# A change to a kernel

A Trainium2 kernel in raw Bass. Each change is traced through the code before it is run; then its result is given, and at the end why.

## The inputs

From the reference program:

~~~python
D_MODEL = 1024
BATCH = 1
SEQ = 256
DEPTH = 2
SGU_CHUNK = 128
SGU_GROUPS = 4
SGU_WIDTH = 512
SGU_GROUP_W = SGU_WIDTH // SGU_GROUPS
SSM_WIDTH = 512
SSM_GROUP = 16
SSM_GROUPS = SSM_WIDTH // SSM_GROUP
SSM_STATE = 64
DT_MIN = 0.001
DT_MAX = 0.1
ATT_HEADS = 8
HEAD_DIM = 64
ATT_WIDTH = ATT_HEADS * HEAD_DIM
MOBA_BLOCK = 256
MOBA_TOPK = 3
Q_CHUNK = 128
N_BRANCH = 3
IN_COLS = 2 * SGU_WIDTH + SSM_WIDTH + 3 * ATT_WIDTH + N_BRANCH * D_MODEL
D_FF = -(-8 * D_MODEL // (3 * 256)) * 256
DN_ALPHA = (2 * DEPTH) ** 0.25
DN_BETA = (8 * DEPTH) ** -0.25
LN_EPS = 1e-5
NEG_INF = -1e30
DEPTH_2 = 1
CTX_LEN = 256
GRID_W = 64
H_M = 8
D_HM = 64
W_M = H_M * D_HM
H_R = 8
D_HR = 64
W_R = H_R * D_HR
MIX_W = W_M + W_R
W_LORA = 64
A_LORA = 64
G_LORA = 128
CONV_K = 3
CONV_CH = 2 * W_M + 3 * W_R
SECTION_WIDTHS = (W_M, W_M, W_R, W_R, W_R, W_M, W_M, 4 * H_M, W_LORA, W_LORA, A_LORA, G_LORA)
IN_COLS_2 = sum(SECTION_WIDTHS)
CHUNK = 64
N_GROUPS = 4
E_PER_GROUP = 8
def setup_inputs(seed=0):
    out = dict(first_inputs(seed))
    for name, value in second_inputs(seed + 1).items():
        if name != "x":
            out[name + "_2"] = value
    return out
def setup_inputs(seed=0):
    import zlib
    import numpy as np
    out = dict(_drawn_inputs(seed))
    spreads = {}
    factors = {'sgu_ln_g': 5.478,
     'sgu_ln_b': 7.02,
     'sgu_b': 4.491,
     'ssm_lambda_re': 64.0,
     'ssm_lambda_im': 28.896,
     'ssm_log_dt': 27.24,
     'ssm_b_re': 37.44,
     'ssm_b_im': 35.856,
     'ssm_c_re': 23.56,
     'ssm_c_im': 30.296,
     'glu_b': 25.149,
     'm_bias_i_2': 3.523,
     'm_norm_w_2': 3.095,
     'r_kk_2': 35.754,
     'r_ka_2': 3.331,
     'r_norm_w_2': 3.056,
     'r_norm_b_2': 14.485,
     'ln2_b_2': 2.823,
     'rt_g_b_2': 4.578,
     'rt_e_b_2': 12.711}
    for name, (base, spread) in spreads.items():
        noise = np.random.default_rng([zlib.crc32(name.encode()), seed]).standard_normal(out[name].shape)
        drawn = base * np.exp(spread * noise) if base else spread * noise
        out[name] = jnp.asarray(drawn.astype(out[name].dtype))
    for name, factor in factors.items():
        out[name] = (out[name] * factor).astype(out[name].dtype)
    return out
~~~

## The kernel

This version passes the check below. Parts that the changes do not touch are left out, as marked.

~~~python
import math
from contextlib import ExitStack
import numpy as np
import concourse.bass as bass
from concourse import mybir
ALU = mybir.AluOpType
ACT = mybir.ActivationFunctionType
AX_X = mybir.AxisListType.X
F32 = mybir.dt.float32
P = 128
D = 1024
DC = D // P
# ... lines 13 to 21 left out
HD = 64
# ... lines 23 to 31 left out
SLOT = 4096
# ... lines 33 to 36 left out
DMAS = {"w13": 2, "pair_in": 2, "one_in": 2}
PAIR_SLOTS = 4
# ... lines 39 to 46 left out
    keys = [("xT", 0), ("xT", 1), ("v", 0), ("xT", 2), ("xT", 3), ("v", 1)] + [("ssm", i) for i in range(2)]
# ... lines 48 to 88 left out
        self.at, base = {}, [0] * n
# ... lines 90 to 102 left out
    def value(self, key, it, ago=0):
# ... lines 104 to 107 left out
    def __init__(self, sem, base=0, it=0, per=0):
        self.sem, self.base, self.it, self.per, self.n = sem, base, it, per, 0
    def count(self):
        self.n += 1
        return self.it * self.per + (self.base + self.n)
# ... lines 113 to 115 left out
class Kit:
    def __init__(self, nc, ctx, phases, events):
# ... lines 118 to 121 left out
        pairs = [ph for ph in phases if ph.name in ("first", "pairs")]
        self.ring = Tickets(ring, lambda ph: ph.units, SLOTS)
        self.landings = Tickets(ring, lambda ph: ph.units, SLOTS, lambda ph, key: DMAS.get(key[0], 1))
        own = Tickets(pairs, lambda ph: ph.units, PAIR_SLOTS)
        self.ring.at |= {key: (SLOTS + b, first, per) for key, (b, first, per) in own.at.items()}
        own = Tickets(pairs, lambda ph: ph.units, PAIR_SLOTS, lambda ph, key: DMAS.get(key[0], 1))
        self.landings.at |= {key: (SLOTS + b, first, per) for key, (b, first, per) in own.at.items()}
        sem = lambda name: ctx.enter_context(nc.semaphore(name))
# ... lines 130 to 135 left out
        self.sem = {name: sem(name) for name in events}
        self.psum = ctx.enter_context(nc.psum_tensor("psum", [P, BANKS, BANK], F32))
        self.slot = ctx.enter_context(nc.sbuf_tensor("ring", [P, SLOTS, SLOT], F32))
    def bank(self, key):
        return self.psum[:, self.banks.at[key][0], :]
    def full(self, key):
        return self.used_up(self.closes[key]) if key in self.closes else self.bank_filled[self.banks.at[key][0]]
    def full_count(self, key, it=0, ago=0):
        if key in self.closes:
            return self.ring.value(self.closes[key], it, ago)[1] + 1
        return self.fills.value(key, it, ago)[1]
    def empty(self, key):
        return self.bank_drained[self.banks.at[key][0]]
    def empty_count(self, key, it=0):
        return self.banks.value(key, it)[1]
    def drained_count(self, key, it=0, ago=0):
        return self.banks.value(key, it, ago)[1] + 1
    def used_up(self, key):
        return self.slot_used[self.ring.at[key][0]]
    def free_count(self, key, it=0):
# ... lines 156 to 158 left out
    def landed_count(self, key, it=0):
# ... lines 160 to 165 left out
    def count(self, name, it=0, n=None):
        unit = 16 if name.startswith("dma_") else 1
        n = self.per[name] if n is None else n
        return it * (self.per[name] * unit) + n * unit
# ... lines 170 to 175 left out
def layer_sync(sp, K, A):
    with sp.Fori(0, DEPTH) as l:
        one = bass.ds(l, 1)
        def par(dst, src, name="dma_params"):
            sp.dma_start(dst, src).then_inc(K.sem[name], 16)
        rows = lambda a: a[one].rearrange("a (k p) n -> p (a k) n", p=P)
        src = {"glu_w": A["glu_w"], "w_a": A["w_branch_a"], "w_b": A["w_branch_b"], "w_c": A["w_branch_c"]}
# ... lines 183 to 239 left out
def layer_tensor(pe, K):
# ... lines 241 to 243 left out
    pairs = cols(T)
    with pe.Fori(0, DEPTH) as l:
# ... lines 246 to 287 left out
        bank = K.bank(("vec", 0))
# ... lines 289 to 292 left out
        bank = K.bank(("wT", 0))
# ... lines 294 to 357 left out
        def attend_scores(h):
# ... lines 359 to 365 left out
            two = [(K.bank(("sc", h + i)), slice(i * HD, i * HD + HD)) for i in range(2)]
# ... lines 367 to 462 left out
        for key in banks:
# ... lines 464 to 487 left out
def layer_scalar(act, K):
    with act.Fori(0, DEPTH) as l:
        def drain(key, dst, fn=ACT.Copy, src=lambda bank: bank, **kw):
            act.wait_ge(K.full(key), K.full_count(key, l))
            act.activation(dst, src(K.bank(key)), fn, **kw).then_inc(K.empty(key), 1)
        pairs = lambda bank: bank.rearrange("p (k n) -> p k n", k=2)
# ... lines 494 to 529 left out
        K.link_act = Chain(K.act_done, 0, l, ACT_LINKS)
# ... lines 531 to 584 left out
        link = Chain(K.pool_done, 0, l, POOL_LINKS)
# ... lines 586 to 634 left out
def layer_vector(dve, K):
    with dve.Fori(0, DEPTH) as l:
        link = Chain(K.dve_done, 0, l, 0)
        link.per = K.dve_links
        V, sv = K.vec, K.sv
        tt_op, ts_op = dve.tensor_tensor, dve.tensor_scalar
# ... lines 641 to 707 left out
        def stats(src, mv, st, n):
# ... lines 709 to 711 left out
            dve.sem_inc(link.sem, 1)
            link.count()
            dve.bn_aggr(mv, st[:, 0:n, :].rearrange("p a b -> p (a b)")).then_inc(link.sem, 1)
# ... lines 715 to 760 left out
        for n in range(HEADS):
# ... lines 762 to 774 left out
            ts_op(K.negmax[:, b, :], K.negmax[:, b, :], -HD ** -0.5, None, ALU.mult).then_inc(K.sem["neg_max"], 1)
# ... lines 776 to 787 left out
        pairs = lambda bank: bank.rearrange("p (k n) -> p k n", k=2)
        def gated(x, i):
# ... lines 790 to 794 left out
            tt_op(out, g, pairs(K.bank(("br", x, i))), ALU.mult).then_inc(K.empty(("br", x, i)), 1)
# ... lines 796 to 836 left out
        for c in range(FFN_UNITS):
            dve.wait_ge(K.empty(("f1", c)), K.drained_count(("f1", c), l))
            dve.wait_ge(K.full(("f3", c)), K.full_count(("f3", c), l))
            tt_op(K.hT[:, 2 * c:2 * c + 2, :], pairs(K.silu[:, c % 2, :]), pairs(K.bank(("f3", c))), ALU.mult).then_inc(K.empty(("f3", c)), 1)
# ... lines 841 to 844 left out
HH = 8
ZS = 2
Z0 = 32
CH = 64
HP = HH // 2
# ... lines 850 to 866 left out
def mid_groups():
    keys = [("bvec", 0)]
# ... lines 869 to 873 left out
    keys += [("rv", c) for c in range(4)] + [("rr", i) for i in range(2)] + [("mk", c) for c in range(4)]
    keys += [("ss", 0), ("ss", 1)] + [("mq", i) for i in range(2)]
    keys += [("mv", i) for i in range(SB)] + [("ss", 2), ("ss", 3)] + [("bs", i) for i in range(2)] + [("mo2", i) for i in range(2)]
    keys += [("gT", 0)]
# ... lines 878 to 884 stand in the diff
    closes = {("mod_row", i): ("ada", i) for i in range(4)} | {("late_row", i): ("ada", c) for i, c in enumerate(LATE)}
    closes |= {("lg", 0): ("w2in", 7)}
    return closes | {("rk", 3): ("w2in", 3), ("rv", 3): ("w2in", 4), ("rr", 1): ("w2in", 2), ("mk", 3): ("w2in", 1),
                     ("mq", 1): ("w2in", 0), ("mv", 3): ("w2in", 5), ("mo2", 1): ("w2in", 6)}
# ... lines 889 to 896 stand in the diff
                keys += [("mr", c, z), ("m", c, z), ("nr", c, z)]
# ... lines 898 to 905 stand in the diff
                keys += [("st", c - 1, z)]
        if c == CHUNKS:
# ... lines 908 to 916 stand in the diff
        keys += [("wu", c, z) for z in range(ZS)]
    return keys
# ... lines 919 to 921 left out
    keys = [(k, hp) for k in ("ym", "yv") for hp in range(HP)]
# ... lines 923 to 936 left out
    keys = [("xg1", 0), ("first", 0), ("first", 1), ("in1", 0), ("putT1", 0), ("hidT1", 0), ("down1", 0)]
# ... lines 938 to 941 left out
    keys = [("in", 0), ("xg", 0), ("xg", 1), ("hidT", 0), ("in", 1), ("down", 0), ("hidT", 1), ("putT", 0), ("down", 1)]
# ... lines 943 to 948 left out
MID_EVENTS = dict(
    dma_vec=17, dma_ctx=1, dma_lora=3, silu_c=2, mod=1, nrm_var=2, nrm_std=2, nrm=2, gate_x=1, gate_ln=1, gates_ready=1,
    rk_center=4, rv_center=4, rr_center=4, mk_center=4, mq_center=4, pick=1, gate_w=1, h_m_done=1,
    conv_mk=4, conv_mq=4, kap_sq=4, ss_root=4, kh=4, bonus_in=2, cum=8,
# ... lines 953 to 959 stand in the diff
    planned=1, chosen_at=1,
    x5_var=2, x5_std=2, x5=2,
# ... lines 962 to 1005 left out
def mid_tensor(pe, K):
    ident = K.ident
    def product(out, pairs_, last=None):
        for i, (a, b) in enumerate(pairs_):
            ins = pe.matmul(out, a, b, start=i == 0, stop=i == len(pairs_) - 1)
        if last:
            ins.then_inc(K.full(last), 1)
# ... lines 1013 to 1017 left out
        bank = K.bank(key)
# ... lines 1019 to 1031 left out
    bank = K.bank(("bvec", 0))
# ... lines 1033 to 1064 left out
    bank = K.bank(("lw", 0))
    product(bank, [(w[:, kc, 32:160], K.hsT[:, kc, :]) for kc in range(DC)], ("lw", 0))
    pe.wait_ge(K.empty(("la", 0)), K.empty_count(("la", 0)))
    bank = K.bank(("la", 0))
    product(bank[0:64, :], [(w[:, kc, 160:224], K.hsT[:, kc, :]) for kc in range(DC)], ("la", 0))
    pe.wait_ge(K.empty(("lg", 0)), K.empty_count(("lg", 0)))
    bank = K.bank(("lg", 0))
# ... lines 1072 to 1094 left out
        bank = K.bank(("al", c))
# ... lines 1096 to 1105 left out
        bank = K.bank(("gl", i))
# ... lines 1107 to 1122 left out
    for i in range(SB):
        pe.wait_ge(K.empty(("mv", i)), K.empty_count(("mv", i)))
        bank = K.bank(("mv", i))
# ... lines 1126 to 1130 left out
        bank = K.bank(("bs", i))
# ... lines 1132 to 1134 left out
    def late_row(i):
        strips(K.c_strip_2, ("late_row", i), ("ada", LATE[i]))
    def late_col(i):
        row, key = ("late_row", i), ("late_col", i)
# ... lines 1139 to 1143 left out
    bank = K.bank(("gT", 0))
    n = Z0 + HH
    for i in range(SB):
        ins = pe.transpose(bank[:, i * n:(i + 1) * n], K.g_row[0:n, i * P:(i + 1) * P], ident[0:n, 0:n])
# ... lines 1148 to 1150 left out
    for i in range(SB):
        pe.wait_ge(K.empty(("mv", i)), K.drained_count(("mv", i)))
    for h in range(HH):
        rows, c = slice((h % 2) * HD, (h % 2) * HD + HD), h // 2
        pe.wait_ge(K.empty(("bG", h)), K.empty_count(("bG", h)))
        bank = K.bank(("bG", h))
# ... lines 1157 to 1168 left out
        hp = h // 2
        pe.wait_ge(K.empty(("em", hp)), K.empty_count(("em", hp)))
        bank = K.bank(("em", hp))
# ... lines 1172 to 1175 left out
        ins.then_inc(K.full(("em", hp)), 1)
        late_row(hp)
        pe.wait_ge(K.empty(("num", hp)), K.empty_count(("num", hp)))
        pe.wait_ge(K.empty(("den", hp)), K.empty_count(("den", hp)))
        num, den = K.bank(("num", hp)), K.bank(("den", hp))
# ... lines 1181 to 1195 stand in the diff
    late_col(4)
    for i in (5, 6, 7):
        late_row(i)
# ... lines 1199 to 1202 left out
    for hp in range(HP):
        pe.wait_ge(K.sem[ready], K.count(ready, 0, hp + 1))
        pe.wait_ge(K.empty((mean, hp)), K.empty_count((mean, hp)))
        bank = K.bank((mean, hp))
        pe.matmul(bank[:, 0:T], K.head_mean, src[:, hp, :], start=True, stop=True).then_inc(K.full((mean, hp)), 1)
    for hp in range(HP):
        pe.wait_ge(K.sem[squared], K.count(squared, 0, hp + 1))
        pe.wait_ge(K.empty((var, hp)), K.empty_count((var, hp)))
        bank = K.bank((var, hp))
# ... lines 1212 to 1217 left out
def mid_scalar(act, K):
    link = Chain(K.act_done, K.act_base)
    def drain(key, dst, fn=ACT.Copy, n=BANK, parts=slice(None), src=lambda b: b, **kw):
# ... lines 1221 to 1223 left out
    bank = K.bank(("bvec", 0))
    act.activation(K.vec2, bank[:, 0:P], ACT.Copy)
    act.activation(K.taps, bank[:, P:P + 9 * CONV_CHUNKS].rearrange("p (t c) -> p t c", c=CONV_CHUNKS), ACT.Copy).then_inc(
# ... lines 1227 to 1232 left out
    act.activation(K.c_strip.rearrange("p k (r n) -> p k r n", n=2), K.c_col.unsqueeze(2).broadcast_to([P, DC, STRIP // 2, 2]),
                   ACT.Copy).then_inc(K.sem["silu_c"], 1)
# ... lines 1235 to 1259 left out
        ins = act.activation(K.row_t[r, :], K.row_t[r, :], ACT.Ln, bias=1.0)
# ... lines 1261 to 1264 left out
    def centre(name, i, base, dst, n):
        act.wait_ge(K.full((name, i)), K.full_count((name, i)))
        bank = K.bank((name, i))
        if n == 1:
            act.activation(dst[:, i, :], bank, ACT.Copy, scale=K.taps[:, 4, base + i:base + i + 1]).then_inc(K.sem[name + "_center"], 1)
# ... lines 1270 to 1300 left out
    for i in range(SB):
        drain(("mv", i), K.mv[:, i, :])
# ... lines 1303 to 1305 left out
    def late_row(i):
        drain(("late_row", i), K.ss_root[:, i % 2, :])
    def late_col(i):
        drain(("late_col", i), K.late_raw[:, i, :], n=2 * (BANK // P))
# ... lines 1310 to 1315 left out
    for hp in range(HP):
        for z in range(ZS):
            for hh in range(2):
                h = 2 * hp + hh
                if hp >= 1 and z == hh == 0:
                    act.wait_ge(K.full(("den", hp - 1)), K.full_count(("den", hp - 1)))
# ... lines 1322 to 1327 left out
                if z == 1:
                    act.wait_ge(K.sem["expo"], K.count("expo", 0, turn_m(hp, z, hh)))
                    act.sem_inc(K.empty(("bG", h)), 1)
        if hp >= 1:
            act.wait_ge(K.sem["h_m"], K.count("h_m", 0, hp))
        drain(("em", hp), K.guard, ACT.Exp)
        late_row(hp)
        drain(("den", hp), K.den_abs, ACT.Abs)
# ... lines 1336 to 1345 left out
    for hp in range(HP):
# ... lines 1347 to 1350 left out
    for hp in range(HP):
# ... lines 1352 to 1356 left out
    link = Chain(K.pool_done, K.pool_base)
# ... lines 1358 to 1372 left out
        at = 0 if z == 0 else CH - 1
# ... lines 1374 to 1385 left out
    for hp in range(HP):
# ... lines 1387 to 1393 left out
    K.pool_base = link.base + link.n
def modulation(dve, K, link, m, sums):
    at = VROWS["b_ada"][0] + 24 * m
# ... lines 1397 to 1400 left out
def mid_vector(dve, K):
    link = Chain(K.dve_done, K.dve_base)
    tt_op, ts_op, stt = dve.tensor_tensor, dve.tensor_scalar, dve.scalar_tensor_tensor
# ... lines 1404 to 1442 left out
        ins = dve.tensor_copy(K.gate_w[:, :, Z0 * k:Z0 * k + HH], w[:, :, lo:lo + HH])
    ins.then_inc(K.sem["gate_w"], 1)
    dve.wait_ge(K.full(("lif", 0)), K.full_count(("lif", 0)))
    bank = K.bank(("lif", 0))
# ... lines 1447 to 1449 left out
        ins = ts_op(K.lf_row[r, :], bank[f, :], K.bias_f[f, :], None, ALU.add)
# ... lines 1451 to 1474 left out
        ins = tt_op(K.neg_m[r, :], K.neg_G[r, :], b[r, T:], ALU.subtract)
# ... lines 1476 to 1480 left out
    def conv(name, key, dst, c, base, lat_only):
        dve.wait_ge(K.full(key), K.full_count(key))
        bank = K.bank(key)
# ... lines 1484 to 1487 left out
        last = None
        for dy, dx in conv_taps():
            w = K.taps[:, 3 * (dy + 1) + dx + 1, base + c:base + c + 1]
            for ctx in ((False,) if lat_only or dy else (False, True)):
                if last is not None:
                    last.then_inc(link.sem, 1)
# ... lines 1494 to 1500 left out
                last = stt(out=o, in0=i, scalar=w, in1=o, op0=ALU.mult, op1=ALU.add)
# ... lines 1502 to 1522 left out
    for c in range(4):
        conv("rv", ("rv", c), K.rv, c, 16, False).then_inc(K.empty(("rv", c)), 1)
        dve.wait_ge(K.empty(("rv", c)), K.drained_count(("rv", c)))
    for c in range(4):
        last = conv("rr", ("rr", c // 2), K.r_T, c, 8, True)
        if c % 2 == 0:
            last.then_inc(link.sem, 1)
            dve.wait_ge(link.sem, link.count())
        else:
            last.then_inc(K.empty(("rr", c // 2)), 1)
# ... lines 1533 to 1539 left out
    for c in range(4):
        last = conv("mk", ("mk", c), K.km, c, 4, False)
        last.then_inc(K.empty(("mk", c)), 1)
        dve.wait_ge(K.empty(("mk", c)), K.drained_count(("mk", c)))
    dve.sem_inc(K.sem["conv_mk"], 4)
# ... lines 1545 to 1558 left out
    for c in range(4):
        last = conv("mq", ("mq", c // 2), K.qm, c, 0, True)
        if c % 2 == 0:
            last.then_inc(link.sem, 1)
            dve.wait_ge(link.sem, link.count())
        else:
            last.then_inc(K.empty(("mq", c // 2)), 1)
    dve.wait_ge(K.empty(("mq", 1)), K.drained_count(("mq", 1)))
    dve.sem_inc(K.sem["conv_mq"], 4)
    key_norm(2)
    key_norm(3)
    for i in range(2):
        dve.wait_ge(K.full(("bs", i)), K.full_count(("bs", i)))
        bank = K.bank(("bs", i)).rearrange("p (k n) -> p k n", k=2)
        tt_op(K.bonus[:, 2 * i:2 * i + 2, :], bank, K.rv[:, 2 * i:2 * i + 2, T:], ALU.mult).then_inc(K.empty(("bs", i)), 1)
# ... lines 1574 to 1577 left out
    for hp in range(HP):
        for z in range(ZS):
            for hh in range(2):
                h = 2 * hp + hh
                dve.wait_ge(K.sem["masked"], K.count("masked", 0, turn_m(hp, z, hh)))
# ... lines 1583 to 1589 left out
                if z == 1:
                    dve.wait_ge(K.empty(("qk", h, 0)), K.drained_count(("qk", h, 0)))
                    dve.wait_ge(K.empty(("qk", h, 1)), K.drained_count(("qk", h, 1)))
                    dve.sem_inc(K.sem["weights_m"], 1)
                else:
                    ins.then_inc(K.sem["weights_m"], 1)
        dve.wait_ge(K.empty(("em", hp)), K.drained_count(("em", hp)))
        dve.wait_ge(K.empty(("den", hp)), K.drained_count(("den", hp)))
# ... lines 1598 to 1601 left out
        dve.wait_ge(K.full(("num", hp)), K.full_count(("num", hp)))
        tt_op(K.guard, K.den_abs, K.bank(("num", hp)), ALU.mult).then_inc(K.empty(("num", hp)), 1)
        dve.wait_ge(K.empty(("num", hp)), K.drained_count(("num", hp)))
# ... lines 1605 to 1607 left out
    for hp in range(HP):
        ts_op(K.mixed[:, hp, :], K.hn_c[:, hp, :], col("m_norm_w", hp), None, ALU.mult).then_inc(link.sem, 1)
        dve.wait_ge(link.sem, link.count())
        ins = tt_op(K.mixed[:, hp, :], K.mixed[:, hp, :], K.mixed_gate[:, hp, :], ALU.mult)
# ... lines 1612 to 1616 left out
    K.dve_base = link.base + link.n
def head_norm_vector(dve, K, link, mean, var, centred, src, normed):
    for hp in range(HP):
# ... lines 1620 to 1622 left out
        dve.sem_inc(K.sem[centred], 1)
    for hp in range(HP):
# ... lines 1625 to 1631 left out
def chunk_at(c, z):
    first = (c // LAT) * T
# ... lines 1634 to 1639 stand in the diff
    return bank[:, 0:HP * n * CH].rearrange("p (u n t) -> p u n t", u=HP, n=n)
# ... lines 1641 to 1646 stand in the diff
        for u in range(HP):
            for i, (a, b) in enumerate(terms):
                for r in HEAD_ROWS:
                    ins = pe.matmul(bank[r, u, :], a[r, u], b[r, u], start=i == 0, stop=i == len(terms) - 1)
        ins.then_inc(K.full(key), 1)
    def drained(*keys):
        for key in keys:
            pe.wait_ge(K.empty(key), K.drained_count(key))
# ... lines 1655 to 1686 stand in the diff
            for i, (a, b) in enumerate(((zt_now, z_now), (z_now, zt_now))):
                if i == 0 and n == LEVELS - 1:
                    continue
                for u in range(HP):
                    for r in HEAD_ROWS:
                        ins = pe.matmul(bank[r, u, i, :], a[r, u], b[r, u], start=True, stop=True)
# ... lines 1693 to 1713 stand in the diff
            each(("gr", c, z), 2, (t.wu[:, :, 0, :], t.own(c, RB, 2)))
        else:
# ... lines 1716 to 1726 stand in the diff
            terms = [(t.own(c, KT), vt), (t.own(c, BT), u0)]
# ... lines 1728 to 1733 stand in the diff
                inner(c, z)
# ... lines 1735 to 1741 stand in the diff
        if c == CHUNKS:
            break
        for n in range(1, LEVELS + 1):
# ... lines 1745 to 1750 stand in the diff
            solved(c, z)
def wkv_scalar(act, K):
# ... lines 1753 to 1759 stand in the diff
        cum = K.cum[:, z, :, at:at + CH]
        one = 1 if z == 0 else 0
        act.activation(t.p[:, c % 2, :, one:one + CH], cum, ACT.Exp, scale=-DECAY_SCALE)
        act.activation(t.p_inv, cum, ACT.Exp, scale=DECAY_SCALE).then_inc(K.sem["decay"], 1)
    def copy(key, dst, src):
        act.wait_ge(K.full(key), K.full_count(key))
        act.activation(dst, src, ACT.Copy).then_inc(K.empty(key), 1)
# ... lines 1767 to 1780 stand in the diff
                for z in range(ZS):
                    key = ("nv", c, z)
                    copy(key, K.wkv[z].own(c, NV), by_pair(K.bank(key), CH))
            if n in (2, 3) and c < CHUNKS - 1:
# ... lines 1785 to 1788 left out
def wkv_vector(dve, K):
    tt_op, stt = dve.tensor_tensor, dve.scalar_tensor_tensor
    spread = lambda a: a.unsqueeze(1).broadcast_to([P, HP, *a.shape[1:]])
    def hats(c, z):
        t, at = K.wkv[z], chunk_at(c, z)
        dve.wait_ge(K.sem["decay"], turn_of(c, z))
        p = t.p[:, c % 2]
        before, upto = (p[:, :, 0:CH], p[:, :, 1:CH + 1]) if z == 0 else (p[:, :, 1:CH + 1], p[:, :, 0:CH])
        kr = t.decayed(c, True)
        tt_op(kr[:, :, 0, :], K.kh[:, :, at:at + CH], before, ALU.mult)
        if c >= LAT:
            tt_op(kr[:, :, 1, :], K.r_T[:, :, at - T:at - T + CH], upto, ALU.mult)
        tt_op(t.kb, K.k_and_a[:, :, :, at:at + CH], t.p_inv.unsqueeze(1).broadcast_to([P, 2, HP, CH]), ALU.mult).then_inc(K.sem["hats"], 1)
    def inner(c, z):
        t, lat = K.wkv[z], c >= LAT
# ... lines 1804 to 1821 stand in the diff
        if c == CHUNKS - 1:
            out, add, n = t.gr[:, :, 0:1, :], t.r_and_one(c)[:, :, 0:1, :], 1
        elif c >= LAT:
# ... lines 1825 to 1827 left out
        tt_op(out, by_two(K.bank(key), n), add, ALU.add).then_inc(K.empty(key), 1)
    def outputs(c, z):
        t = K.wkv[z]
        if c >= LAT:
# ... lines 1832 to 1834 left out
            if c < LAT + LAT // 2:
                dve.tensor_copy(y, by_pair(K.bank(key), CH)).then_inc(K.empty(key), 1)
            else:
                before = ("y", 2 * LAT - 1 - (c - LAT), 1 - z)
                dve.wait_ge(K.empty(before), K.drained_count(before))
                tt_op(y, y, by_pair(K.bank(key), CH), ALU.add).then_inc(K.empty(key), 1)
        if c < CHUNKS - 1:
            key = ("st", c, z)
            last = t.p[:, c % 2, :, CH:CH + 1] if z == 0 else t.p[:, c % 2, :, 0:1]
# ... lines 1844 to 1856 stand in the diff
        for z in range(ZS):
            if c < CHUNKS:
# ... lines 1859 to 1874 left out
def wkv_tiles_gpsimd(pool, K):
    link = Chain(K.pool_done, K.pool_base)
# ... lines 1877 to 1881 left out
    pool.memset(K.masks.rearrange("p z n t -> p (z n t)"), 1.0).then_inc(link.sem, 1)
    pool.wait_ge(link.sem, link.count())
    pool.memset(K.one, 0.0).then_inc(link.sem, 1)
    pool.wait_ge(link.sem, link.count())
    for r in HEAD_ROWS:
# ... lines 1887 to 1893 left out
        pool.affine_select(out=K.one[r, :], in_=K.one[r, :], compare_op=ALU.not_equal, fill=1.0, base=0, pattern=[[-1, CH]],
                           channel_multiplier=1).then_inc(link.sem, 1)
# ... lines 1896 to 1903 stand in the diff
        pool.wait_ge(link.sem, link.count())
    K.pool_base = link.base + link.n
    pool.sem_inc(K.sem["wkv_tiles"], 1)
# ... lines 1907 to 1911 left out
        src = A["w_out_2"]
# ... lines 1913 to 1946 left out
        bank = K.bank(("out2", tt, hf))
# ... lines 1948 to 1962 left out
        bank = K.bank(("rt", tt))
# ... lines 1964 to 1992 left out
        ins = pe.matmul(out, K.earlier, K.chosen[:, tt, :], start=tt == 0, stop=True)
# ... lines 1994 to 2007 left out
def tail_scalar(act, K):
    def gate_rows(i):
# ... lines 2010 to 2015 left out
        for hf in range(2):
            act.wait_ge(K.full((name, hf)), K.full_count((name, hf)))
            act.activation(K.g_rows[:, i, hf * BANK:(hf + 1) * BANK], K.bank((name, hf)), ACT.Copy).then_inc(K.empty((name, hf)), 1)
# ... lines 2019 to 2039 left out
    for tt in range(TT):
        for hf in range(2):
# ... lines 2042 to 2044 left out
            act.activation(half, bank, ACT.Copy).then_inc(K.empty(("h2", tt, hf)), 1)
# ... lines 2046 to 2064 left out
def tail_vector(dve, K):
    link = Chain(K.dve_done, K.dve_base)
    tt_op, ts_op, stt = dve.tensor_tensor, dve.tensor_scalar, dve.scalar_tensor_tensor
    col = lambda name, i=0, n=1: K.vec2[:, VROWS[name][0] + i:VROWS[name][0] + i + n]
    for z in range(ZS):
        dve.wait_ge(K.empty(("y", CHUNKS - 1, z)), K.drained_count(("y", CHUNKS - 1, z)))
# ... lines 2071 to 2113 left out
    K.dve_base = link.base + link.n
def route(dve, K, link, tt):
    tt_op, ts_op, stt = dve.tensor_tensor, dve.tensor_scalar, dve.scalar_tensor_tensor
    dve.wait_ge(K.full(("rt", tt)), K.full_count(("rt", tt)))
    bank = K.bank(("rt", tt))
# ... lines 2119 to 2168 left out
    tt_op, ts_op, stt = dve.tensor_tensor, dve.tensor_scalar, dve.scalar_tensor_tensor
# ... lines 2170 to 2242 left out
    bank = K.bank(("xg1", 0))
# ... lines 2244 to 2256 left out
    bank = K.bank(("in1", 0))
    for kc in range(DC):
        pe.matmul(bank[0:PLACES, :], K.xg[:, kc, 0:PLACES], up[:, kc, :], start=kc == 0, stop=kc == DC - 1)
        ins = pe.matmul(bank[PLACES:P, :], K.xg[:, kc, 0:PLACES], gate[:, kc, :], start=kc == 0, stop=kc == DC - 1)
# ... lines 2261 to 2264 left out
        ins = pe.transpose(K.bank(("putT1", 0))[0:PLACES, tt * P:(tt + 1) * P], K.weight_at[:, tt, 0:PLACES], K.ident)
# ... lines 2266 to 2270 left out
        ins = pe.transpose(K.bank(("hidT1", 0))[:, kc * PLACES:(kc + 1) * PLACES], hid[:, kc, :], K.ident[0:PLACES, 0:PLACES])
# ... lines 2272 to 2276 left out
    bank = K.bank(("down1", 0))
# ... lines 2278 to 2344 left out
def pair_scalar(act, K):
# ... lines 2346 to 2360 left out
    with act.Fori(0, PAIRS) as i, act.If(i * 2 < blocks):
# ... lines 2362 to 2372 left out
        for q in range(2):
            act.wait_ge(K.full(("xg", q)), K.full_count(("xg", q), i))
            act.activation(K.xg[:, 4 * q:4 * q + 4, :], by_pair(K.bank(("xg", q))), ACT.Copy).then_inc(K.empty(("xg", q)), 1)
        hidden_turned(1)
        act.wait_ge(K.full(("putT", 0)), K.full_count(("putT", 0), i))
        act.activation(K.put_T.rearrange("p a b -> p (a b)"), K.bank(("putT", 0))[:, 0:T], ACT.Copy).then_inc(K.empty(("putT", 0)), 1)
# ... lines 2379 to 2381 left out
        ins = dve.tensor_scalar(K.hit[:, tt, 0, 0:n], slots, K.place[:, tt, 0:1], None, ALU.is_equal)
# ... lines 2383 to 2385 left out
        ins = dve.scalar_tensor_tensor(out=K.chosen_at[:, tt, 0:n], in0=slots, scalar=K.place[:, tt, 1:2], in1=K.hit[:, tt, 0, 0:n],
                                       op0=ALU.is_equal, op1=ALU.add)
# ... lines 2388 to 2397 left out
        ins = dve.tensor_tensor(K.weight_at[:, tt, 0:n], K.hit[:, tt, 1, 0:n], K.hit[:, tt, 2, 0:n], ALU.add)
# ... lines 2399 to 2407 left out
def pair_vector(dve, K):
    blocks = block_count(dve, K)
    link = Chain(K.place_done)
# ... lines 2411 to 2423 left out
    dve.sem_inc(K.empty(("in1", 0)), 1)
# ... lines 2425 to 2430 left out
    dve.sem_inc(K.empty(("down1", 0)), 1)
# ... lines 2432 to 2441 left out
    with dve.Fori(0, PAIRS) as i, dve.If(i * 2 < blocks):
        link = Chain(K.place_done, FIRST_LINKS, i, PLACE_LINKS)
        weigh(dve, K, link, 2 * PLACES, "weighted")
        def hidden(j):
# ... lines 2446 to 2449 left out
            dve.sem_inc(K.empty(("in", j)), 1)
        def out(j):
# ... lines 2452 to 2456 left out
            dve.sem_inc(K.empty(("down", j)), 1)
# ... lines 2458 to 2472 left out
        dve.sem_inc(link.sem, 1)
        link.count()
def finish_vector(dve, K):
    link = Chain(K.dve_done, K.dve_base)
# ... lines 2477 to 2492 left out
        self.sbuf, self.size, self.at, self.top = sbuf, size, 0, 0
# ... lines 2494 to 2504 left out
def layer_tiles(K, tile):
# ... lines 2506 to 2535 left out
    K.bbar_re, K.bbar_im = (h.rearrange("p a b -> p (a b)")[:, 0:ST * 32].rearrange("p (a b) -> p a b", a=ST)
                            for h in (K.h_re, K.h_im))
# ... lines 2538 to 2567 stand in the diff
    return a.rearrange("p (a b) -> p a b", a=n)
def second_tiles(K, tile):
    K.head_ones, K.head_mean, K.masks, K.one, K.vec2 = tile(P), tile(P), tile(2 * ZS, CH), tile(CH), tile(P)
# ... lines 2571 to 2585 left out
    rest = tile.at
# ... lines 2587 to 2609 left out
    K.pick = pick.rearrange("p (z h) n -> p z h n", z=ZS)
    K.go_on = split(flat(pick[:, 0:ZS * S_ALL // P, :]), ZS)
    K.gate_w = pick[:, ZS * S_ALL // P:, :]
# ... lines 2613 to 2620 stand in the diff
    K.chosen_at, K.weight_at, K.put_T, K.xg = tile(TT, P), tile(TT, P), tile(TT, P), tile(DC, P)
    K.p_silu = tile(2, D_EXPERT)
    assert tile.at <= tail
# ... lines 2624 to 2630 left out
    own = [tile(SLOT) for _ in range(2)]
# ... lines 2632 to 2637 left out
def constants(pool, K):
# ... lines 2639 to 2643 left out
    for credit in K.bank_drained + K.slot_used:
        pool.sem_inc(credit, 1)
# ... lines 2646 to 2649 left out
    pool.sem_inc(K.sem["params_free"], 1)
# ... lines 2651 to 2666 left out
def program(nc, A, out):
# ... lines 2668 to 2673 left out
    with ExitStack() as ctx:
# ... lines 2675 to 2725 left out
        def _(dve):
            for landed in (K.dma_x, K.dma_x_2):
                dve.wait_ge(landed, 16)
                dve.sem_inc(K.sem["x_in"], 2)
# ... lines 2730 to 2750 left out
~~~

## The check

Each version is built for the chip and then run in the instruction-level simulator with its race detector on. The run must end, and the outputs must be finite and agree with the reference within bounds. A version can fail by a data race, a semaphore race, a deadlock, NaN or inf, wrong values, a read of memory that it has not written, or a refusal by the build. The simulator fills memory that was never written with NaN and refuses most reads of bytes that still belong to an earlier tile.

## Change 1, to the kernel above

~~~diff
--- before.py
+++ after.py
@@ -878,7 +878,7 @@
     for h in range(HH):
         keys += [("bG", h), ("qk", h, 0), ("qk", h, 1)]
         if h % 2:
-            keys += [("em", h // 2), ("late_row", h // 2), ("num", h // 2), ("den", h // 2), ("late_col", h // 2)]
+            keys += [("em", h // 2), ("late_row", h // 2), ("den", h // 2), ("num", h // 2), ("late_col", h // 2)]
     keys += [("late_row", 4)] + [(k, hp) for k in ("hm", "hv") for hp in range(HP)] + [("late_col", 4)]
     return keys + [("late_row", 5), ("late_row", 6), ("late_col", 5), ("late_row", 7), ("late_col", 6), ("late_col", 7)]
 def mid_closes():
@@ -889,8 +889,9 @@
 LEVELS = 6
 CHUNKS = S_ALL // CH
 LAT = T // CH
+JOINED = range(2, LEVELS - 1)
 def wkv_groups():
-    keys = []
+    keys = [("vt", i) for i in range(CHUNKS // 2)]
     for c in range(CHUNKS + 1):
         for z in range(ZS):
             if c < CHUNKS:
@@ -898,8 +899,8 @@
             if c > 1:
                 keys += [("gr", c - 1, z)]
         for z in range(ZS):
-            if c < CHUNKS:
-                keys += [("t1", c, z), ("t2", c, z)]
+            if LAT <= c < CHUNKS:
+                keys += [("t1", c, z)]
             if c > LAT:
                 keys += [("y", c - 1, z)]
             if 0 < c < CHUNKS:
@@ -908,9 +909,11 @@
             break
         for n in range(1, LEVELS + 1):
             for z in range(ZS):
+                if n in JOINED:
+                    keys += [("pt", n, c, z)]
                 if n < LEVELS:
                     keys += [("pw", n, c, z)]
-                if n > 1:
+                if n > 1 and n not in JOINED:
                     keys += [("iv", n, c, z)]
             if n == 1:
                 keys += [("nv", c, z) for z in range(ZS)]
@@ -953,7 +956,8 @@
     expo=16, masked=16, weights_m=16, h_m=4, hm_sq=4, hm_nrm=4,
     hm_c=4, zeros=1, rows_clear=1, km=1, qm=1,
 )
-CHUNK_EVENTS = dict(wkv_tiles=1, decay=CHUNKS * ZS, hats=CHUNKS * ZS, inv_start=CHUNKS * ZS)
+CHUNK_EVENTS = dict(wkv_tiles=1, one_ready=1, decay=CHUNKS * ZS, hats=CHUNKS * ZS, inv_start=CHUNKS * ZS, strict=(CHUNKS + LAT) * ZS,
+                    pairs=LAT * ZS)
 TAIL_EVENTS = dict(
     y_ready=4, y_c=4, y_sq=4, y_nrm=4, mixed_r=4, diag=2, dma_ln3=2, dma_rt=4, dma_ln5=2,
     x3_var=2, x3_std=2, x3=2, x4_var=2, x4_std=2, x4=2, rt_exp=2, rt_e2=2, route=2,
@@ -1181,15 +1185,15 @@
         for z in range(ZS):
             cols = slice(z * T, (z + 1) * T)
             pe.wait_ge(K.sem["weights_m"], K.count("weights_m", 0, turn_m(hp, z, 1)))
-            for bank, lhs in ((num, lambda s, hh: K.mv[:, s, hh * HD:(hh + 1) * HD]), (den, lambda s, hh: K.ones[:, 0:HD])):
+            for bank, lhs in ((den, lambda s, hh: K.ones[:, 0:HD]), (num, lambda s, hh: K.mv[:, s, hh * HD:(hh + 1) * HD])):
                 for s in range(SB):
                     for hh in (h - 1, h):
                         out = slice((hh % 2) * HD, (hh % 2) * HD + HD)
                         ins = pe.matmul(bank[out, cols], lhs(s, hh), K.st[:, hh % 2, z, s, :], start=s == 0, stop=s == SB - 1)
-                if bank is num:
+                if bank is den:
                     a = ins
-        a.then_inc(K.full(("num", hp)), 1)
-        ins.then_inc(K.full(("den", hp)), 1)
+        a.then_inc(K.full(("den", hp)), 1)
+        ins.then_inc(K.full(("num", hp)), 1)
         late_col(hp)
     late_row(4)
     head_norm_tensor(pe, K, "hm", "hv", "h_m", "hm_sq", K.mixed[:, 0:4, :])
@@ -1634,6 +1638,10 @@
     return first + (c % LAT) * CH if z == 0 else first + T - CH - (c % LAT) * CH
 def turn_of(c, z):
     return c * ZS + z + 1
+def strict_of(c, z):
+    return 2 * turn_of(c, z) if c < LAT else turn_of(c, z) + LAT * ZS
+def grown_by(n, c, z):
+    return ("pw" if n in JOINED else "iv", n, c, z)
 def by_pair(bank, n=P):
     return bank[:, 0:HP * n].rearrange("p (u n) -> p u n", u=HP)
 def by_two(bank, n=2):
@@ -1641,6 +1649,9 @@
 HEAD_ROWS = [slice(h * HD, (h + 1) * HD) for h in range(2)]
 def wkv_tensor(pe, K):
     one = K.one
+    def values_at(c, z):
+        at = chunk_at(c, z)
+        return K.rv[:, :, at:at + CH]
     def each(key, n, *terms):
         pe.wait_ge(K.empty(key), K.empty_count(key))
         bank = by_pair(K.bank(key), n * CH)
@@ -1655,32 +1666,50 @@
     def inner(c, z):
         t, lat = K.wkv[z], c >= LAT
         pe.wait_ge(K.sem["hats"], turn_of(c, z))
-        kr = t.decayed(c, lat)
-        each(("mr", c, z), 2 if lat else 1, (t.b, kr))
-        each(("m", c, z), 1, (t.decayed(c, False)[:, :, 0, :], t.b))
-        each(("nr", c, z), 2 if lat else 1, (t.k, kr))
+        kr = t.decayed(c, True) if lat else t.decayed_and_one(c)
+        each(("mr", c, z), 2, (t.b, kr))
+        key = ("m", c, z)
+        pe.wait_ge(K.empty(key), K.empty_count(key))
+        bank = by_two(K.bank(key))
+        for u in range(HP):
+            for r in HEAD_ROWS:
+                ins = pe.matmul(bank[r, u], t.decayed(c, False)[r, u, 0, :], t.b_and_one(u)[r], start=True, stop=True)
+        ins.then_inc(K.full(key), 1)
+        each(("nr", c, z), 2, (t.k, kr))
     def turned(c, z):
-        t = K.wkv[z]
-        at = chunk_at(c, z)
-        v, kr = K.rv[:, :, at:at + CH], t.decayed(c, False)[:, :, 0, :]
-        for name, two in (("t1", (t.b, t.k)), ("t2", (v, kr))):
-            key = (name, c, z)
-            pe.wait_ge(K.empty(key), K.empty_count(key))
-            bank = by_two(K.bank(key))
-            for i, src in enumerate(two):
-                for u in range(HP):
-                    for r in HEAD_ROWS:
-                        ins = pe.matmul(bank[r, u, i, :], src[r, u, :], one[r, :], start=True, stop=True)
-            ins.then_inc(K.full(key), 1)
+        t, key = K.wkv[z], ("t1", c, z)
+        pe.wait_ge(K.empty(key), K.empty_count(key))
+        bank = by_two(K.bank(key))
+        for i, src in enumerate((t.b, t.k)):
+            for u in range(HP):
+                for r in HEAD_ROWS:
+                    ins = pe.matmul(bank[r, u, i, :], src[r, u, :], one[r, :], start=True, stop=True)
+        ins.then_inc(K.full(key), 1)
+    def values_turned(i):
+        key = ("vt", i)
+        pe.wait_ge(K.empty(key), K.empty_count(key))
+        bank = by_two(K.bank(key))
+        for j in range(2):
+            at = (2 * i + j) * CH
+            for u in range(HP):
+                for r in HEAD_ROWS:
+                    ins = pe.matmul(bank[r, u, j, :], K.rv[r, u, at:at + CH], one[r, :], start=True, stop=True)
+        ins.then_inc(K.full(key), 1)
     def level(n, c, z):
         t = K.wkv[z]
         now = t.powers(n - 1)
         z_now, zt_now = now[:, :, 0, :], now[:, :, 1, :]
         if n == 1:
-            drained(("mr", c, z), ("m", c, z))
+            if c >= LAT:
+                drained(("mr", c, z))
+            pe.wait_ge(K.sem["strict"], strict_of(c, z))
+        elif n - 1 in JOINED:
+            drained(("pt", n - 1, c, z), ("pw", n - 1, c, z))
         else:
             drained(("pw", n - 1, c, z))
-        if n < LEVELS:
+        if n in JOINED:
+            each(("pt", n, c, z), 1, (z_now, zt_now))
+        elif n < LEVELS:
             key = ("pw", n, c, z)
             pe.wait_ge(K.empty(key), K.empty_count(key))
             bank = by_two(K.bank(key))
@@ -1693,21 +1722,26 @@
             ins.then_inc(K.full(key), 1)
         if n == 2:
             pe.wait_ge(K.sem["inv_start"], turn_of(c, z))
-        elif n > 2:
+        elif n > 2 and n - 1 not in JOINED:
             drained(("iv", n - 1, c, z))
-        if n > 1:
+        if n in JOINED:
+            each(("pw", n, c, z), 2, (zt_now, t.power_and_inv(n - 1)))
+        elif n > 1:
             each(("iv", n, c, z), 1, (zt_now, t.inv))
     def values(c, z):
-        drained(("nr", c, z), ("t2", c, z))
+        if c >= LAT:
+            drained(("nr", c, z))
+        else:
+            pe.wait_ge(K.sem["pairs"], turn_of(c, z))
         t = K.wkv[z]
-        each(("nv", c, z), 1, (t.nk[:, :, 0, :], t.own(c, VT)))
+        each(("nv", c, z), 1, (t.nk[:, :, 0, :], values_at(c, z)))
     def solved(c, z):
         t = K.wkv[z]
-        drained(("iv", LEVELS, c, z), ("nv", c, z))
+        drained(("iv", LEVELS, c, z), ("nv", c, z), ("m", c, z))
         each(("wu", c, z), 2, (t.inv, t.own(c, KRT, 2)))
     def moved(c, z):
         t = K.wkv[z]
-        drained(("wu", c, z), ("t1", c, z))
+        drained(("wu", c, z), ("t1" if c >= LAT else "mr", c, z))
         if c == CHUNKS - 1:
             each(("gr", c, z), 1, (t.wu[:, :, 0, :], t.own(c, RB)))
         elif c >= LAT:
@@ -1716,11 +1750,13 @@
             each(("gr", c, z), 1, (t.wu[:, :, 0, :], t.own(c, BT)))
     def outputs(c, z):
         t = K.wkv[z]
-        u0, vt = t.wu[:, :, 1, :], t.own(c, VT)
+        u0, vt = t.wu[:, :, 1, :], values_at(c, z)
         if c > 0:
             drained(("gr", c, z), ("st", c - 1, z))
         else:
-            drained(("wu", c, z), ("t1", c, z))
+            drained(("wu", c, z), ("mr", c, z))
+        if c < LAT:
+            drained(("nr", c, z))
         if c >= LAT:
             each(("y", c, z), 1, (u0, t.own(c, RB)), (vt, t.nk[:, :, 1 + c % 2, :]), (t.s, t.gr[:, :, 0, :]))
         if c < CHUNKS - 1:
@@ -1728,6 +1764,9 @@
             if c > 0:
                 terms += [(t.gr[:, :, 1, :], t.s)]
             each(("st", c, z), 1, *terms)
+    pe.wait_ge(K.sem["one_ready"], K.count("one_ready"))
+    for i in range(CHUNKS // 2):
+        values_turned(i)
     for c in range(CHUNKS + 1):
         for z in range(ZS):
             if c < CHUNKS:
@@ -1735,7 +1774,7 @@
             if c > 1:
                 moved(c - 1, z)
         for z in range(ZS):
-            if c < CHUNKS:
+            if LAT <= c < CHUNKS:
                 turned(c, z)
             if c > 0:
                 outputs(c - 1, z)
@@ -1745,6 +1784,9 @@
             for z in range(ZS):
                 level(n, c, z)
             if n == 1:
+                if c == 0:
+                    for i in range(CHUNKS // 2):
+                        drained(("vt", i))
                 for z in range(ZS):
                     values(c, z)
         for z in range(ZS):
@@ -1753,7 +1795,7 @@
     def decay(c, z):
         t = K.wkv[z]
         if c > 0:
-            act.wait_ge(K.full(("t2", c - 1, z)), K.full_count(("t2", c - 1, z)))
+            act.wait_ge(K.full(("m", c - 1, z)), K.full_count(("m", c - 1, z)))
         if c > 1:
             act.wait_ge(K.empty(("st", c - 2, z)), K.drained_count(("st", c - 2, z)))
         at = chunk_at(c, z)
@@ -1767,14 +1809,29 @@
     act.wait_ge(K.sem["wkv_tiles"], K.count("wkv_tiles"))
     for z in range(ZS):
         decay(0, z)
+    for i in range(CHUNKS // 2):
+        copy(("vt", i), K.rv[:, :, 2 * i * CH:2 * (i + 1) * CH], by_pair(K.bank(("vt", i)), 2 * CH))
     for c in range(CHUNKS):
         for z in range(ZS):
+            t, strict = K.wkv[z], strict_of(c, z)
+            if c < LAT:
+                act.wait_ge(K.sem["strict"], strict - 1)
+                copy(("mr", c, z), t.own(c, BT), by_two(K.bank(("mr", c, z)))[:, :, 1, :])
+            act.wait_ge(K.sem["strict"], strict)
+            copy(("m", c, z), t.own(c, KRT), by_two(K.bank(("m", c, z)))[:, :, 1, :])
+        for z in range(ZS):
             t = K.wkv[z]
-            copy(("t1", c, z), t.own(c, BT, 2), by_two(K.bank(("t1", c, z))))
-            copy(("t2", c, z), t.own(c, VT, 2), by_two(K.bank(("t2", c, z))))
+            if c < LAT:
+                act.wait_ge(K.sem["pairs"], turn_of(c, z))
+                copy(("nr", c, z), t.own(c, KT), by_two(K.bank(("nr", c, z)))[:, :, 1, :])
+            else:
+                copy(("t1", c, z), t.own(c, BT, 2), by_two(K.bank(("t1", c, z))))
         for n in range(1, LEVELS):
             for z in range(ZS):
                 t, key = K.wkv[z], ("pw", n, c, z)
+                if n in JOINED:
+                    copy(("pt", n, c, z), t.powers(n)[:, :, 1, :], by_pair(K.bank(("pt", n, c, z)), CH))
+                    continue
                 last = slice(1 if n == LEVELS - 1 else 0, 2)
                 copy(key, t.powers(n)[:, :, last, :], by_two(K.bank(key))[:, :, last, :])
             if n == 1:
@@ -1804,18 +1861,23 @@
         n = 2 if lat else 1
         key = ("mr", c, z)
         dve.wait_ge(K.full(key), K.full_count(key))
-        tt_op(t.strict_out(c, lat), by_two(K.bank(key), n), spread(K.masks[:, z, 0:n, :]), ALU.mult).then_inc(K.empty(key), 1)
-        key = ("m", c, z)
-        dve.wait_ge(K.full(key), K.full_count(key))
-        tt_op(t.powers(0)[:, :, 1, :], by_pair(K.bank(key), CH), spread(K.masks[:, 1 - z, 0, :]), ALU.mult).then_inc(K.empty(key), 1)
-        dve.wait_ge(K.empty(("mr", c, z)), K.drained_count(("mr", c, z)))
+        ins = tt_op(t.strict_out(c, lat), by_two(K.bank(key))[:, :, 0:n, :], spread(K.masks[:, z, 0:n, :]), ALU.mult)
+        ins.then_inc(K.empty(key) if lat else K.sem["strict"], 1)
+        dve.wait_ge(K.full(("m", c, z)), K.full_count(("m", c, z)))
+        tt_op(t.powers(0)[:, :, 1, :], by_two(K.bank(("m", c, z)))[:, :, 0, :], spread(K.masks[:, 1 - z, 0, :]), ALU.mult).then_inc(
+            K.sem["strict"], 1)
+        if lat:
+            dve.wait_ge(K.empty(key), K.drained_count(key))
+        else:
+            dve.wait_ge(K.sem["strict"], strict_of(c, z) - 1)
         tt_op(t.inv, t.powers(0)[:, :, 0, :], spread(K.one), ALU.add).then_inc(K.sem["inv_start"], 1)
     def pairs(c, z):
         t, lat = K.wkv[z], c >= LAT
         n = 2 if lat else 1
         key = ("nr", c, z)
         dve.wait_ge(K.full(key), K.full_count(key))
-        tt_op(t.pairs_out(c, lat), by_two(K.bank(key), n), spread(K.masks[:, z, 0:n, :]), ALU.mult).then_inc(K.empty(key), 1)
+        ins = tt_op(t.pairs_out(c, lat), by_two(K.bank(key))[:, :, 0:n, :], spread(K.masks[:, z, 0:n, :]), ALU.mult)
+        ins.then_inc(K.empty(key) if lat else K.sem["pairs"], 1)
     def moved(c, z):
         t, key = K.wkv[z], ("gr", c, z)
         dve.wait_ge(K.full(key), K.full_count(key))
@@ -1844,13 +1906,17 @@
             dve.wait_ge(K.full(key), K.full_count(key))
             tt_op(t.s, by_pair(K.bank(key), CH), last.broadcast_to([P, HP, CH]), ALU.mult).then_inc(K.empty(key), 1)
     def grow(n, c, z):
-        t, key = K.wkv[z], ("iv", n, c, z)
+        t, key, last = K.wkv[z], grown_by(n, c, z), grown_by(n - 1, c, z)
         if n == 2:
             dve.wait_ge(K.sem["inv_start"], turn_of(c, z))
         else:
-            dve.wait_ge(K.empty(("iv", n - 1, c, z)), K.drained_count(("iv", n - 1, c, z)))
+            dve.wait_ge(K.empty(last), K.drained_count(last))
         dve.wait_ge(K.full(key), K.full_count(key))
-        tt_op(t.inv, t.inv, by_pair(K.bank(key), CH), ALU.add).then_inc(K.empty(key), 1)
+        if n in JOINED:
+            ins = tt_op(t.power_and_inv(n), by_two(K.bank(key)), t.zero_and_inv, ALU.add)
+        else:
+            ins = tt_op(t.inv, t.inv, by_pair(K.bank(key), CH), ALU.add)
+        ins.then_inc(K.empty(key), 1)
     for z in range(ZS):
         hats(0, z)
     for c in range(CHUNKS + 1):
@@ -1896,8 +1962,13 @@
         pool.wait_ge(link.sem, link.count())
     pool.iota(K.rank, pattern=[[-1, EXPERTS]], base=EXPERTS, channel_multiplier=0, allow_small_or_imprecise_dtypes=True).then_inc(link.sem, 1)
     pool.wait_ge(link.sem, link.count())
+    pool.sem_inc(K.sem["one_ready"], 1)
     pool.wait_ge(K.sem["h_m_done"], K.count("h_m_done"))
     for t in K.wkv:
+        pool.memset(t.zero, 0.0).then_inc(link.sem, 1)
+        pool.wait_ge(link.sem, link.count())
+        pool.tensor_copy(t.kb_and_one[:, 2 * HP, :], K.one).then_inc(link.sem, 1)
+        pool.wait_ge(link.sem, link.count())
         pool.tensor_copy(t.kr[:, :, 4, :], K.one.unsqueeze(1).broadcast_to([P, HP, CH])).then_inc(link.sem, 1)
         pool.wait_ge(link.sem, link.count())
         pool.memset(t.p.rearrange("p i u t -> p (i u t)"), 1.0).then_inc(link.sem, 1)
@@ -2538,30 +2609,39 @@
     K.angle, K.pool_tmp = tile(BANK), tile(2, BANK)
 class Wkv:
     def __init__(self, tile):
-        self.x = tile(HP * 17, CH).rearrange("p (u n) t -> p u n t", u=HP)
+        self.x = tile(HP * 16, CH).rearrange("p (u n) t -> p u n t", u=HP)
         self.nk = tile(HP * 3, CH).rearrange("p (u n) t -> p u n t", u=HP)
         self.kr = tile(HP * 5, CH).rearrange("p (u n) t -> p u n t", u=HP)
         self.wu, self.gr = (tile(HP * 2, CH).rearrange("p (u n) t -> p u n t", u=HP) for _ in range(2))
-        self.kb = tile(2 * HP, CH).rearrange("p (i u) t -> p i u t", i=2)
+        self.kb_and_one = tile(2 * HP + 1, CH)
+        self.kb = self.kb_and_one[:, 0:2 * HP, :].rearrange("p (i u) t -> p i u t", i=2)
         self.p = tile(2 * HP, CH + 1).rearrange("p (i u) t -> p i u t", i=2)
         self.p_inv, self.s = tile(HP, CH), tile(HP, CH)
-        self.inv = self.x[:, :, 4, :]
+        self.zero, self.inv, self.zero_and_inv = self.x[:, :, 0, :], self.x[:, :, 5, :], self.x[:, :, 0:6:5, :]
         self.k, self.b = self.kb[:, 0], self.kb[:, 1]
     def powers(self, n):
-        return self.x[:, :, 2 * (n % 2):2 * (n % 2) + 2, :]
+        return self.x[:, :, 1 + 2 * (n % 2):3 + 2 * (n % 2), :]
     def own(self, c, i, n=1):
-        at = 5 + 6 * (c % 2) + i
+        at = 6 + 5 * (c % 2) + i
         return self.x[:, :, at, :] if n == 1 else self.x[:, :, at:at + n, :]
     def strict_out(self, c, lat):
-        return self.x[:, :, 0:6 + 6 * (c % 2):5 + 6 * (c % 2), :] if lat else self.x[:, :, 0:1, :]
+        return self.x[:, :, 1:7 + 5 * (c % 2):5 + 5 * (c % 2), :] if lat else self.x[:, :, 1:2, :]
     def pairs_out(self, c, lat):
         return self.nk[:, :, 0:2 + c % 2:1 + c % 2, :] if lat else self.nk[:, :, 0:1, :]
     def decayed(self, c, lat):
         at = 2 * (c % 2)
         return self.kr[:, :, at:at + 2, :] if lat else self.kr[:, :, at:at + 1, :]
+    def decayed_and_one(self, c):
+        at = 2 * (c % 2)
+        return self.kr[:, :, at:5:4 - at, :]
+    def b_and_one(self, u):
+        return self.kb_and_one[:, HP + u:2 * HP + 1:HP - u, :]
+    def power_and_inv(self, n):
+        at = 1 + 2 * (n % 2)
+        return self.x[:, :, at:6:5 - at, :]
     def r_and_one(self, c):
         return self.kr[:, :, 1:5:3, :] if c % 2 == 0 else self.kr[:, :, 3:5, :]
-RB, BT, KT, VT, KRT, NV = range(6)
+RB, BT, KT, KRT, NV = range(5)
 def flat(a):
     return a.rearrange("p a b -> p (a b)")
 def split(a, n):
@@ -2613,8 +2693,9 @@
     assert ZS * S_ALL // P + DC <= ZS * HH
     K.g_col, K.taps, K.vrows2, K.crows = tile(SB, Z0 + HH), tile(9, CONV_CHUNKS), tile(P), tile(2, P)
     K.bias_i, K.bias_f = tile(1), tile(1)
-    tile.at = rest
+    top, tile.at = tile.at, rest
     K.wkv = [Wkv(tile) for _ in range(ZS)]
+    tile.at = max(tile.at, top)
     K.sel, K.eps, K.g_col_2, K.late_raw = tile(2), tile(2), tile(2, DC), tile(len(LATE), 2 * (BANK // P))
     K.c_strip, K.c_strip_2 = (flat(a)[:, 0:DC * STRIP].rearrange("p (k r) -> p k r", r=STRIP) for a in (K.bonus, K.bonus_in))
     tile.at = rest
~~~

### Trace

1. Hunks in order.
- `mid_groups`, `mid_tensor`: the `den` and `num` banks, matmuls and full signals swap.
- `wkv_groups`: adds `vt` and `pt`, drops `t2`, keeps `t1` only for `LAT <= c`, drops `iv` for n = 2..4.
- Events: `one_ready`, `strict`, `pairs`.
- Tensor queue: `mr`, `m`, `nr` become two wide and carry transposes; `values_turned`; joined levels.
- Scalar queue: new copies into `K.rv`, BT, KRT, KT and `powers(n)[1]`.
- Vector queue: new signals; joined `grow`.
- Pool: `one_ready`, `t.zero`, the ninth row of `kb_and_one`.
- Tiles: x has 16 slots, new strides; `tile.at = max(tile.at, top)`.

2. Does the early `den` signal free `K.st` too soon? `num` for z=1 still reads `K.st` after `a.then_inc(K.full(("den", hp)), 1)`. The scalar loop waits on `den` hp-1 at the next hp, but it already met that count in `drain(("den", hp), ...)`, so that wait adds nothing. The next pair's `bG` and `qk` matmuls are issued after `num` of hp-1, and TensorE matmuls complete in program order, as the Trainium skill's TensorE page states. A consumer of `bG(2hp)` or `qk(2hp)` therefore follows the last `num` read. The scalar lines that wait for `bG` are left out, though a read of that bank needs it. The vector product waits for `num` full itself. Both empties are awaited before either group, so the swapped banks cannot jam.

3. Sizes: the 8 bank indices used below take BANKS as 8. T = 256 and S_ALL = 512 give CHUNKS = 8, LAT = 4, ZS = 2, HP = 4.

4. Slots of x. 0 is zero, 1-2 even powers, 3-4 odd powers, 5 inv, 6-10 and 11-15 own. `strict_out` gives `1:7:5` = 1,6 and `1:12:10` = 1,11, both landing on RB. `own(c, KRT, 2)` is KRT,NV; `own(c, RB, 2)` is RB,BT; `own(c, BT, 2)` is BT,KT. `power_and_inv`: `1:6:4` = 1,5 and `3:6:2` = 3,5. `zero_and_inv` is 0,5. All fit within 16.

5. Fused transposes. `decayed_and_one`: `0:5:4` = 0,4 and `2:5:2` = 2,4; slot 4 is the identity that the pool writes. So `mr` half 1 is b transposed (BT) and `nr` half 1 is k transposed (KT). `b_and_one(u)`: 4,8 / 5,8 / 6,8 / 7,8; b lies in rows 4-7 and row 8 is `K.one`, so `m` half 1 is KRT. The pool writes row 8 and slot 4 before `wkv_tiles`, which gates decay, then hats, then these matmuls.

6. Values in place. `vt(i)` transposes chunks 2i and 2i+1 into 4 x 2 x 64 = 512 columns, and the copy returns them to `K.rv[:, :, 2 * i * CH:2 * (i + 1) * CH]` in the same u, chunk layout. Both directions' `chunk_at` values are multiples of 64, so `values_at` hits whole transposed chunks. Overwriting follows the full signal; the first `nv` follows `drained(("vt", i))` for all four. The bonus reader released its `bs` bank, which the tensor queue had to reclaim long before `vt`. Whether unseen later code reads `K.rv` is not shown.

7. Counts of `strict`. For c<4 two per turn: 2..16. For c>=4 one per turn: turn 9 gives 17, turn 16 gives 24 = (8+4)*2. At (0,1) the `mr` copy waits for 3 and the `m` copy for 4; the vector queue issues 1,2 for z=0 then 3,4. `pairs` runs 1..8 = LAT*ZS. Vector reads of `mr`, `m`, `nr` complete before the scalar read of the same bank, so no bank collision.

8. Were needed waits lost with `t2`? Of the results of c-1, `decay(c)` now waits only for `m(c-1)`, while `nr` and `t1` of c-1 still read `kb` after it, and hats(c) rewrites `kb`. The scalar queue reaches decay(c+1) inside the n = 2, 3 loop, after its copies of `t1(c)` (c>=4) or `nr(c)` (c<4), each preceded by a wait on full. Hats waits for decay, so both reads have finished. `p_inv` is covered: `m(c-1)` waited for hats(c-1).

9. Joined levels. `JOINED` is 2,3,4. Level 2: `pt` makes zt squared from powers(1); `pw` multiplies zt by slots 3,5, giving z squared and z*inv. `grow(2)` adds slots 0,5 and writes 1,5. Level 3 waits for both `pt` and `pw` of level 2 and reads 1,5. Level 5 waits for `pt(4)`, `pw(4)`; its `pw` makes only half 1, and the copy takes `slice(1, 2)`. Level 6 waits for `pw(5)`, `iv(5)`. In `grow`, predecessors are inv_start, pw2, pw3, pw4, iv5. Writes to powers(n) follow matmuls at level n, after readers of powers(n-2). One PSUM input and in-place equal addresses are legal.

10. Is each relocated result awaited? `solved` adds `m` for KRT. `moved` takes `mr` for BT below LAT, `t1` above. `outputs` adds `nr` for KT below LAT; above, `moved` has already drained `t1`. Level 1 waits `strict`, plus `mr` drained above LAT. Below LAT the inverse start waits for `strict_of - 1`, its own slot-1 write; above, it waits for `mr` drained, which that write signals.

11. Bank cycles with 8 banks. At c=0: vt 0-3, mr 4, m 5, nr 6, mr 7, then `m(0,1)` on 0 and `nr(0,1)` on 1 need `vt` copies, which wait only on issued work. `pt2` z=0 takes bank 6, whose `nr` the scalar queue frees before any power copy. In c=2,3, `st` takes the `mr`, `m` banks and `pw1` the `nr` bank; all freed after `strict` and `pairs`, which need no later tensor work. At c=5 the `st` on `nr`'s bank needs pairs before outputs; the old `y` took the same place. The vector loop body is left out.

12. New dependence: `pt(3)` needs `grow(2)` on both z, and decay(c+1,1) follows n=3. A hats of z=1 placed before both `grow(2)` calls would jam; its placement is left out. Previously `pw3` of z=1 already stood behind `iv(2)` of z=0, so hats of z=1 had to follow at least one `grow(2)`.

13. Pool and space. `t.zero` is a three-dimensional strided memset over [128,4,64]; no stated rule forbids it. Per direction x loses 1024 bytes and `kb` gains 256. The `max` with `top` keeps `sel` and `late_raw` clear of mid tiles. `one_ready` follows the completed writes of `K.one`.

14. No fault follows from the printed lines. The riskiest access is hats(c+1) overwriting `kb` after the weakened decay wait, closed by `copy(("t1", c, z), ...)` and the `nr` copy standing ahead of decay on the scalar queue. The residual risk is the unseen vector order. The version is expected to pass.

Verdict before the run: it passes the check (chance of passing: 80 in 100).

### Result

The version passed the check. It also gave the right result on a Trainium2 chip.

## Why change 1 passed

A near version failed with a data race:

~~~text
PsumBankConflict: PSUM bank conflict (core 0): Activation READ(psum) and the earlier DVE READ(psum) both use PSUM bank 7, partitions 0-31, and nothing orders them: the earlier instruction is DVE instruction #872 and engine Activation is only synchronized with DVE instructions through #871.
Prior Instruction I-10757 : DVE TensorTensor wait:S[bank7_filled]>=39 out=[dt.float32@arena_set+22947:[[40856, 128], [1088, 4], [1, 64]]] in=[dt.float32@arena_set+22947:[[40856, 128], [1088, 4], [1, 64]], dt.float32@psum_set+3648:[[4096, 128], [128, 4], [1, 64]]] op=AluOpType.add  update:S[bank7_drained]++1
[cut]
~~~

From that version to this one (the hunks that bear on the fault; 6 others are left out):

~~~diff
--- before.py
+++ after.py
@@ -1707,6 +1705,5 @@
             pe.wait_ge(K.sem["strict"], strict_of(c, z))
         elif n - 1 in JOINED:
-            drained(("pt", n - 1, c, z))
-            pe.wait_ge(K.sem["z_copied"], copied_of(n - 1, c, z))
+            drained(("pt", n - 1, c, z), ("pw", n - 1, c, z))
         else:
             drained(("pw", n - 1, c, z))
@@ -1835,6 +1832,4 @@
                 if n in JOINED:
                     copy(("pt", n, c, z), t.powers(n)[:, :, 1, :], by_pair(K.bank(("pt", n, c, z)), CH))
-                    act.wait_ge(K.full(key), K.full_count(key))
-                    act.activation(t.powers(n)[:, :, 0, :], by_two(K.bank(key))[:, :, 0, :], ACT.Copy).then_inc(K.sem["z_copied"], 1)
                     continue
                 last = slice(1 if n == LEVELS - 1 else 0, 2)
@@ -1918,6 +1913,9 @@
             dve.wait_ge(K.empty(last), K.drained_count(last))
         dve.wait_ge(K.full(key), K.full_count(key))
-        more = by_two(K.bank(key))[:, :, 1, :] if n in JOINED else by_pair(K.bank(key), CH)
-        tt_op(t.inv, t.inv, more, ALU.add).then_inc(K.empty(key), 1)
+        if n in JOINED:
+            ins = tt_op(t.power_and_inv(n), by_two(K.bank(key)), t.zero_and_inv, ALU.add)
+        else:
+            ins = tt_op(t.inv, t.inv, by_pair(K.bank(key), CH), ALU.add)
+        ins.then_inc(K.empty(key), 1)
     for z in range(ZS):
         hats(0, z)
@@ -1968,4 +1966,6 @@
     pool.wait_ge(K.sem["h_m_done"], K.count("h_m_done"))
     for t in K.wkv:
+        pool.memset(t.zero, 0.0).then_inc(link.sem, 1)
+        pool.wait_ge(link.sem, link.count())
         pool.tensor_copy(t.kb_and_one[:, 2 * HP, :], K.one).then_inc(link.sem, 1)
         pool.wait_ge(link.sem, link.count())
@@ -2618,13 +2618,13 @@
         self.p = tile(2 * HP, CH + 1).rearrange("p (i u) t -> p i u t", i=2)
         self.p_inv, self.s = tile(HP, CH), tile(HP, CH)
-        self.inv = self.x[:, :, 4, :]
+        self.zero, self.inv, self.zero_and_inv = self.x[:, :, 0, :], self.x[:, :, 5, :], self.x[:, :, 0:6:5, :]
         self.k, self.b = self.kb[:, 0], self.kb[:, 1]
     def powers(self, n):
-        return self.x[:, :, 2 * (n % 2):2 * (n % 2) + 2, :]
+        return self.x[:, :, 1 + 2 * (n % 2):3 + 2 * (n % 2), :]
     def own(self, c, i, n=1):
-        at = 5 + 6 * (c % 2) + i
+        at = 6 + 5 * (c % 2) + i
         return self.x[:, :, at, :] if n == 1 else self.x[:, :, at:at + n, :]
     def strict_out(self, c, lat):
-        return self.x[:, :, 0:6 + 6 * (c % 2):5 + 6 * (c % 2), :] if lat else self.x[:, :, 0:1, :]
+        return self.x[:, :, 1:7 + 5 * (c % 2):5 + 5 * (c % 2), :] if lat else self.x[:, :, 1:2, :]
     def pairs_out(self, c, lat):
         return self.nk[:, :, 0:2 + c % 2:1 + c % 2, :] if lat else self.nk[:, :, 0:1, :]
~~~

The weakest place is the joined `pw` bank, which holds two results: z squared in half 0 and the inverse's increment in half 1. In this version the Vector queue alone reads it: `tt_op(t.power_and_inv(n), by_two(K.bank(key)), t.zero_and_inv, ALU.add)` moves half 0 by adding the zero slot and grows the inverse in the same instruction. The Scalar queue reads only the `pt` bank, and `drained(("pt", n - 1, c, z), ("pw", n - 1, c, z))` awaits both.

The near version split the bank between two engines. Scalar copied `by_two(K.bank(key))[:, :, 0, :]`, while Vector added `[:, :, 1, :]`; for that bank both waited only for the same full signal, and nothing ordered the two reads. The message fits: the earlier Vector add reads PSUM from element 3648 = 7 × 512 + 64 with step 128, which is half 1 of bank 7. The Activation instruction is not printed; it is likely that half-0 copy.

The deciding rule stands in the message and on the Trainium skill's PSUM page: two engines may not use one bank and quadrant together, reads against reads and disjoint columns included. By that page the split can harm a chip run whenever the two reads overlap in time; no chip run of the near version is shown.

The trace in hindsight. Step 9 came nearest: it has `grow(2)` take both halves of `pw`, but never asks which engines read that bank. Step 7 applies the collision question to `mr`, `m` and `nr` only, and step 14 names `kb` as the riskiest place, so the near version's fault is not addressed.

Step 8 (where decay stands), step 11 (bank rotation and starting bank) and step 12 (where hats stands) rest on left-out lines, as does the Vector order in step 7. The pass settles for the checker that the unseen hats placement does not jam, that the strided memset builds, and that no later reader is hurt by the transposed `K.rv`.

To carry over. When a change packs two matmul results into one PSUM bank, list which engines read each half: two engines reading disjoint columns of one bank and quadrant need an order between them, or one engine must read both halves.
